# A change to a kernel

A Trainium2 kernel in raw Bass. Each change is traced through the code before it is run; then its result is given, and at the end why.

## The inputs

From the reference program:

~~~python
D_MODEL = 1024
BATCH = 1
SEQ = 512
DEPTH = 2
N_MEM = 256
EPS = 1e-6
HEAD_DIM = 128
RET_HEADS = D_MODEL // (2 * HEAD_DIM)
RET_DK = HEAD_DIM
RET_DV = HEAD_DIM
RET_CHUNK = 128
ROPE_BASE = 10000.0
HG_HEADS = D_MODEL // (2 * HEAD_DIM)
HG_DK = HEAD_DIM
HG_DV = HEAD_DIM
HG_CHUNK = 64
F_FLOOR = 1e-6
DSA_HEADS = D_MODEL // HEAD_DIM
DSA_HD = HEAD_DIM
DSA_BRANCHES = ((128, 1), (512, 4), (2048, 16))
DSA_BLOCK = 128
REL_BUCKETS = 32
REL_MAX_DIST = 2048
XA_HEADS = 4
XA_HD = D_MODEL // XA_HEADS
D_FF = ((8 * D_MODEL // 3 + 127) // 128) * 128
CONV_W = 3
N_EVEN = (DEPTH + 1) // 2
N_ODD = DEPTH // 2
EV_SIZES = (RET_HEADS * RET_DK, RET_HEADS * RET_DK, RET_HEADS * RET_DV, RET_HEADS * RET_DV,
            HG_HEADS * HG_DK, HG_HEADS * HG_DK, HG_HEADS * HG_DV, HG_HEADS * HG_DV)
EV_IN = sum(EV_SIZES)
EV_OUT = RET_HEADS * RET_DV + HG_HEADS * HG_DV
OD_IN = 3 * DSA_HEADS * DSA_HD
OD_OUT = DSA_HEADS * DSA_HD
HEAD_DIM_2 = 64
D_ATTN = D_MODEL // 2
def setup_inputs(seed=0):
    out = dict(first_inputs(seed))
    for name, value in second_inputs(seed + 1).items():
        if name != "x":
            out[name + "_2"] = value
    return out
def setup_inputs(seed=0):
    import zlib
    import numpy as np
    out = dict(_drawn_inputs(seed))
    spreads = {}
    factors = {'ev_ret_norm_g': 3.48,
     'ev_hg_norm_g': 3.3,
     'od_q_norm_g': 8.0,
     'od_k_norm_g': 8.0,
     'xa_norm_g': 8.0,
     'xa_mem_norm_g': 6.813,
     'xa_q_norm_g': 8.0,
     'xa_k_norm_g': 8.0,
     'ffn_conv_b': 4.454,
     'q_norm_g_2': 21.444,
     'k_norm_g_2': 8.0,
     'norm_ffn_g_2': 3.242,
     'pool_scale_2': 3.101}
    for name, (base, spread) in spreads.items():
        noise = np.random.default_rng([zlib.crc32(name.encode()), seed]).standard_normal(out[name].shape)
        drawn = base * np.exp(spread * noise) if base else spread * noise
        out[name] = jnp.asarray(drawn.astype(out[name].dtype))
    for name, factor in factors.items():
        out[name] = (out[name] * factor).astype(out[name].dtype)
    return out
~~~

## The kernel

This version passes the check below. Parts that the changes do not touch are left out, as marked.

~~~python
import contextlib
import math
import numpy as np
import concourse.bass as bass
from concourse import mybir
F32 = mybir.dt.float32
F32R = mybir.dt.float32r
I32 = mybir.dt.int32
ALU = mybir.AluOpType
ACT = mybir.ActivationFunctionType
AX = mybir.AxisListType
P = 128
S = 512
M = 256
D = 1024
KT = D // P
ST = S // P
# ... lines 18 to 21 left out
UNIT = 2048
P1 = {}
for _name, _n in (("mix", KT), ("xa", KT), ("mem", KT), ("xq", 2), ("xk", 2), ("ffn", KT),
                  ("cw", 3 * FT), ("cb", FT)):
    P1[_name] = (sum(n for _, n in P1.values()), _n)
P1_N = sum(n for _, n in P1.values())
PX = {}
for _name, _n in (("ret", 4), ("hg", 4), ("lb", 12), ("oq", 1), ("ok", 1)):
    PX[_name] = (sum(n for _, n in PX.values()), _n)
PX_N = sum(n for _, n in PX.values())
P2 = {}
for _name, _n in (("mix", KT), ("q", 1), ("k", 1), ("cw", 6), ("ps", KT), ("ffn", KT)):
    P2[_name] = (sum(n for _, n in P2.values()), _n)
P2_N = sum(n for _, n in P2.values())
UNITS_1 = (70, 66)
UNITS_2 = 64
N_UNITS = sum(UNITS_1) + 2 * UNITS_2
JOBS_1 = (68, 66)
# ... lines 40 to 45 stand in the diff
HG_BLOCK = 4
def fox_row(r):
    return 2 * (r // 8) + r % 2, r % 8 // 2
E_W = 640
# ... lines 50 to 90 left out
        self.base, self.off = 0, 0
# ... lines 92 to 103 left out
        self.job = Pos()
        self.unit = Pos()
# ... lines 106 to 118 left out
        self.pv = Pos()
# ... lines 120 to 130 left out
        before = {k: (pos.base, pos.off) for k, pos in self.all.items()}
# ... lines 132 to 136 left out
        for k, (base, off) in before.items():
# ... lines 138 to 142 left out
        before = {k: (pos.base, pos.off) for k, pos in self.all.items()}
# ... lines 144 to 150 left out
def program(nc, a, out, scratch):
    ctx = contextlib.ExitStack()
    with ctx:
        WS_T = 44
        base = (nc.sbuf_base + 31) // 32 * 32
        ws = ctx.enter_context(nc.sbuf_tensor("ws", [P, WS_T, S], F32))
        assert nc.sbuf_base - base == WS_T * S * 4
        wsr = nc.alloc_sbuf_tensor_at("wsr", [P, WS_T, S], F32R, offset=base)
        def sb(name, shape, dt=F32):
            return ctx.enter_context(nc.sbuf_tensor(name, shape, dt))
        def sem(name):
            return ctx.enter_context(nc.semaphore(name))
# ... lines 163 to 165 left out
        raw = sb("raw", [P, 2, UNIT])
        wH = sb("wH", [P, 2, UNIT], F32R)
        wL = sb("wL", [P, 2, UNIT], F32R)
# ... lines 169 to 199 left out
        G = ctx.enter_context(nc.psum_tensor("G", [P, 4, S], F32))
        psS = ctx.enter_context(nc.psum_tensor("psS", [P, 2, S], F32))
        psT = ctx.enter_context(nc.psum_tensor("psT", [P, 2, S], F32))
        st = psS[:, 0, 0:64]
        QR, KR, V0, RG, SD, GQ, KEY, CUM, GI, GG, DEC, RST = 0, 4, 8, 12, 16, 19, 23, 27, 31, 35, 39, 43
        ROT = 16
        OS, XC, OS2 = QR, KR, KEY
        ZA, ZB, DD, SX2, SX1, RO = 8, 35, 0, 12, 16, 39
        KX, MV, XQ, XP, XPT = 12, 16, 20, 28, 32
        MEMT, MH, ML = (4, 24), (0, 28), (8, 32)
        XOL, XOH = 0, 36
        OQ, OK, OV, OE, OP, OPT = 0, 8, 16, 24, 32, 36
        FQ, FK, FV, FP, CDEC, FNC, FPT, CX, CB, CC, PX_, PINV, PL = 0, 4, 8, 12, 42, 16, 24, 32, 34, 36, 38, 40, 42
        MG, GATE, MGH, MGL = 8, 16, 24, 32
        rb_pair = rbt.unsqueeze(1).to_broadcast([P, 2, S])
        def blocks(t, half):
# ... lines 216 to 221 left out
        at = 0
        for half in (8, 16, 32, 64, 128):
            n = S // half
            sums[half] = ws[:, SD + 2, at:at + 4 * n].rearrange("p (h n) -> p h n", h=4)
            at += 4 * n
# ... lines 227 to 231 left out
        xv = flat(MV, 4).rearrange("p (t c) -> p t c", c=D)
# ... lines 233 to 242 left out
        raw_in = [sem("raw_in0"), sem("raw_in1")]
        wh_ready, wl_ready = sem("wh_ready"), sem("wl_ready")
        job_done, job_free, piece_done = sem("job_done"), sem("job_free"), sem("piece_done")
        act_read = sem("act_read")
        sq_ready, sq_used = sem("sq_ready"), sem("sq_used")
        ms_ready, rs_ready = sem("ms_ready"), sem("rs_ready")
# ... lines 249 to 252 left out
        s_done, mx_ready, p_exp, p_ready = sem("s_done"), sem("mx_ready"), sem("p_exp"), sem("p_ready")
# ... lines 254 to 300 left out
        def _(sp):
            half = UNIT // 2
            def load_x(m):
                sp.dma_start(x[:, 2 * m:2 * m + 2, :], a["x"][:, 2 * m:2 * m + 2, :]).then_inc(x_in[m], 16)
            sp.dma_start(par1[:], a["par1"]).then_inc(g_in, 16)
            load_x(0)
            sp.dma_start(raw[:, 0, 0:half], a["units"][0][:, 0:half]).then_inc(half_in, 16)
            load_x(1)
            sp.dma_start(raw[:, 0, half:UNIT], a["units"][0][:, half:UNIT]).then_inc(raw_in[0], 16)
            load_x(2)
            load_x(3)
            sp.dma_start(raw[:, 1, :], a["units"][1]).then_inc(raw_in[1], 16)
# ... lines 313 to 325 stand in the diff
                    if n == 5:
                        sp.wait_ge(c_ready, l + 1)
                        sp.dma_start(scratch[:, 0:S], ws[0:8, CDEC, :]).then_inc(c_out, 16)
                        sp.wait_ge(c_out, l * 16 + 16)
                        for part, (h0, h1) in enumerate(((0, 2), (2, 8))):
                            sp.dma_start(ws[:, FNC + h0:FNC + h1, :],
                                         scratch[h0:h1, 0:S].unsqueeze(0).to_broadcast([P, h1 - h0, S]))\
                                .then_inc(c_in[part], 16)
                    sp.wait_ge(wl_ready, first + (n - 1))
                    sp.dma_start(raw[:, n % 2, :], a["units"][first + of]).then_inc(raw_in[n % 2], 16)
                with sp.Fori(len(ORDER_2) // 2, UNITS_2 // 2) as i:
                    for j in range(2):
                        sp.wait_ge(wl_ready, first + i * 2 + (j - 1))
                        sp.dma_start(raw[:, j, :], a["units"][first + i * 2 + j]).then_inc(raw_in[j], 16)
            for m in range(3):
                sp.wait_ge(job_free, JOBS_ALL - 1 + m)
                sp.dma_start(out[:, 2 * m:2 * m + 2, :], x[:, 2 * m:2 * m + 2, :]).then_inc(out_done, 16)
            sp.wait_ge(tile_out, 1)
            sp.dma_start(out[:, 6, :], x[:, 6, :]).then_inc(out_done, 16)
            sp.wait_ge(tile_out, 2)
            sp.dma_start(out[:, 7, :], x[:, 7, :]).then_inc(out_done, 16)
            sp.wait_ge(out_done, 80)
        @block.tensor
        def _(pe):
            c = Counts(pe)
            def take_unit():
                pe.wait_ge(wl_ready, c.unit.v + 1)
            def take_job():
                pe.wait_ge(job_free, c.job.v + 1)
            def end_job(mm):
                mm.then_inc(job_done, 1)
                c.job.off += 1
            def passes(o, w0, w1, op, k, cols, first, last, swap=False, u=None):
                u = c.unit.p if u is None else u
                for n, (w, h) in enumerate(((wH, op[0]), (wH, op[1]), (wL, op[0]))):
                    wt, mv = w[:, u, w0:w1], h[:, k, cols]
                    mm = pe.matmul(o, mv if swap else wt, wt if swap else mv,
                                   start=first and n == 0, stop=last and n == 2)
                return mm
# ... lines 365 to 390 left out
            def stats(kind, m, ntt=ST, npairs=4, st=st, added=None):
                if m == 0:
                    wait(pe, ms_ready, c.stat.v)
# ... lines 394 to 418 left out
            def total():
                pe.wait_ge(sum_ready, c.sm.v + 1)
                wait(pe, ms_ready, c.stat.v)
# ... lines 422 to 440 left out
            def last_tiles(op, pieces):
# ... lines 442 to 444 left out
                for t in range(2):
                    for n in (1, 2):
                        if t == 0:
                            pe.wait_ge(wl_ready, c.unit.v + n + 1)
# ... lines 449 to 479 left out
            def first_jobs(spread_out=True, halves_in=False):
                def first(k):
                    if halves_in and k == 4:
                        take_unit()
# ... lines 484 to 489 left out
                if halves_in:
                    pe.wait_ge(w0_ready, 1)
                    take_job()
                    end_job(two_tiles(h_op, range(KT), operand=first))
                    c.unit.off += 1
                else:
# ... lines 496 to 502 stand in the diff
                for s_ in range(rows + PV_LAG):
                    if s_ < rows:
                        if s_ == 12:
                            pe.wait_ge(last_ready, l + 1)
                            pe.wait_ge(job_free, last_query)
                        wait(pe, scores_read, c.row.v + (s_ - 1))
# ... lines 509 to 514 stand in the diff
                        wait(pe, pt_ready, c.row.v + (r - 1))
                        for kt in range(nk(r)):
                            mm = pe.transpose(psT[:, r % 2, kt * P:kt * P + P], probs(r)[:, kt * P:kt * P + P],
                                              ident[:])
                        mm.then_inc(t_done, 1)
                    r = s_ - PV_LAG
                    if r >= 0:
                        pe.wait_ge(pt_ready, c.row.v + (r + 1))
                        if r == 0:
                            pe.wait_ge(ms_ready, keys_read + 4)
                        if r % (ST * per_job) == 0:
                            take_job()
                        mm = pv(r // ST, r % ST)
                        if r % (ST * per_job) == ST * per_job - 1:
                            end_job(mm)
                c.row.off += rows
                c.lay.off += 1
            h_op, a_op = (hH, hL), (aH, aL)
            m_ops = [(mH[l], mL[l]) for l in range(2)]
# ... lines 534 to 557 left out
            def bias_rows(part):
                if part == 0:
                    pe.wait_ge(b33_in, 32)
                    pe.wait_ge(b33_mask, 1)
                    pe.wait_ge(ms_ready, c.stat.v)
# ... lines 563 to 570 left out
            for l in range(2):
                if l == 0:
# ... lines 573 to 647 left out
                    for lev in range(8):
                        for h in range(4):
# ... lines 650 to 655 left out
                            if n == 0:
                                pe.wait_ge(ms_ready, c.stat.v)
# ... lines 658 to 703 left out
                    def out_part(n, ks):
                        for k in ks:
                            if k == 0:
                                pe.wait_ge(wl_ready, unit0 + n + 1)
# ... lines 708 to 726 left out
                else:
# ... lines 728 to 751 left out
                    values = c.job.off
                    out0 = values + 6
                    def out_tiles(t, kts):
                        for k in kts:
                            if t == 0:
                                pe.wait_ge(pv_free, c.pv.v + k + 1)
# ... lines 758 to 766 left out
                    def fill(s_):
                        if s_ in FILL_V2:
                            value_quarter(FILL_V2.index(s_))
                        elif s_ in FILL_V3:
                            value_quarter(FILL_V3.index(s_))
                        elif s_ in FILL_O:
                            n = FILL_O.index(s_)
                            if n == 0:
                                take_unit()
                            out_tiles(n % 2, range(n // 2 * 3, n // 2 * 3 + 3))
# ... lines 777 to 781 left out
                    def score(r):
# ... lines 783 to 786 left out
                    pe.wait_ge(ms_ready, c.stat.v)
                    for s_ in range(32 + PV_LAG):
                        if s_ < 32:
                            wait(pe, mx_ready, c.row.v + (s_ - 1))
                            score(s_).then_inc(s_done, 1)
# ... lines 792 to 801 left out
                        if r >= 0:
                            h, qt = r // ST, r % ST
                            pe.wait_ge(pt_ready, c.row.v + (r + 1))
                            if qt == 0:
                                pe.wait_ge(job_free, values + 2 + 2 * (h // 2))
                                if h > 1:
                                    pe.wait_ge(pv_free, c.pv.v + h - 1)
                            for kt in range(qt + 1):
                                mm = pe.matmul(G[:, 1 + 2 * (h % 2), qt * P:qt * P + P], ov[:, kt, h * P:h * P + P],
                                               opt[:, h % 2, kt, qt * P:qt * P + P], start=(kt == 0), stop=(kt == qt))
                            if qt == ST - 1:
                                mm.then_inc(pv_done, 1)
                    c.row.off += 32
                    c.lay.off += 1
                    residual(od_op, mem=True, begun=(begun,))
# ... lines 817 to 823 stand in the diff
                        token_major(m_ops[l], ntt=2)
                    if j == 0:
                        total()
                    if j == 1:
# ... lines 828 to 830 left out
                keys_read = c.stat.v
                for j in range(4):
                    plain(h_op, operand=normed if j == 0 else None)
                    spread(w=M)
                    if j:
                        pe.wait_ge(ms_ready, c.stat.v)
                        stats("pair", j - 1, npairs=j, st=st if j < 3 else G[:, c.job.p * 2, :],
                              added=7 * l + 4 + j)
                c.nrm.off += 8
                def score(r):
                    h, qt = r // ST, r % ST
                    for t in range(2):
                        mm = pe.matmul(psS[:, r % 2, 0:M], ws[:, XQ + 2 * h + t, qt * P:qt * P + P],
                                       kx[:, 2 * h + t, :], start=(t == 0), stop=(t == 1))
                    return mm
                def pv(h, qt):
                    for t in range(2):
                        for kt in range(2):
                            mm = pe.matmul(G[:, c.job.p * 2 + t, qt * P:qt * P + P],
# ... lines 850 to 856 stand in the diff
                first_jobs()
                stats("half", 0, npairs=1)
                pe.wait_ge(fw_ready, c.lay.v - 2)
                take_job()
                for k in range(KT):
                    for n, (w, h) in enumerate(((fH, hH), (fH, hL), (fL, hH))):
                        mm = pe.matmul(G[:, c.job.p * 2, :], w[:, k * 8:k * 8 + P], h[:, k, :],
                                       start=(k == 0 and n == 0), stop=(k == KT - 1 and n == 2))
                end_job(mm)
                stats("half", 0, npairs=1)
                def token(tt, o):
                    for k in range(KT):
                        mm = passes(o, k * 256, k * 256 + 256, h_op, k, slice(tt * P, tt * P + P),
                                    k == 0, k == KT - 1, swap=True)
# ... lines 871 to 903 left out
                def key_norm():
                    pe.wait_ge(ms_ready, c.stat.v)
                    spread(o=G[:, 3, :], pair=True)
                def fill(s_):
                    if 12 <= s_ < 16:
                        value_quarter(s_ % 4)
                    elif s_ < 36:
                        quarter(s_ % 4)
                    if s_ == 5:
                        pe.wait_ge(job_free, before + 2)
                        stats("half", 0, npairs=1, st=G[:, 3, :])
                    elif s_ == 9:
                        key_norm()
                    elif s_ == 11:
                        pe.wait_ge(kn_read, (c.lay.v - 2) * 2 - 1)
                        key_norm()
                    elif s_ == 13:
                        pe.wait_ge(pv_free, c.pv.v + 1)
                        stats("half", 0, npairs=1, st=G[:, 1, :])
                def score(r):
# ... lines 924 to 938 left out
                pe.wait_ge(ms_ready, c.stat.v)
                before = c.job.v
                for d in range(16 + 2):
                    if d < 16:
# ... lines 943 to 948 left out
                        for r in (2 * d, 2 * d + 1):
                            score(r).then_inc(s_done, 1)
# ... lines 951 to 960 left out
                    if d == 7:
                        values = c.job.v + 2
                    r = 2 * d - 4
                    if r >= 0:
# ... lines 965 to 967 left out
                        elif r == 16:
                            pe.wait_ge(job_free, values)
                            pe.wait_ge(ms_ready, c.stat.v)
                        elif r == 24:
                            pe.wait_ge(pv_free, c.pv.v + 2)
# ... lines 973 to 978 left out
                for n in range(2):
                    pe.wait_ge(pv_free, c.pv.v - 1 + n)
# ... lines 981 to 1020 left out
        def _(act):
            c = Counts(act, act_chain)
            activation = nc.scalar.activation
            def split(done=job_done, count=None):
                g = c.unit
                act.wait_ge(raw_in[g.p], (g.base + (g.off - g.p)) * 8 + 16)
                if count is not None:
                    act.wait_ge(done, count)
                activation(wH[:, g.p, :], raw[:, g.p, :], ACT.Copy).then_inc(wh_ready, 1)
                g.off += 1
            def step(read=None, unit=True):
                act.wait_ge(job_done, c.job.v + 1)
                g = G[:, c.job.p * 2:c.job.p * 2 + 2, :]
                if read:
                    read(g)
                c.job.off += 1
                if unit:
                    split(job_done, c.job.v)
# ... lines 1039 to 1042 left out
            def store(dst, func):
                def read(g):
                    activation(dst, g, func).then_inc(act_read, 1)
                    c.ar.off += 1
                return read
# ... lines 1048 to 1053 left out
            def residual(pieces=False, mem=None, gain=None, begun=False, final=False):
# ... lines 1055 to 1058 left out
                for jj in range(4):
# ... lines 1060 to 1064 left out
                    if final:
                        if jj < 3:
                            c.job.off += 1
                            act.wait_ge(job_done, c.job.v)
# ... lines 1069 to 1077 left out
                    split(job_done, c.job.v)
                    if mem is not None and jj == 1:
                        heads([mH[mem][:, k, :] for k in range(KT)], M)
            def attention(rows, nk, probs, exp, copy, out_h, per_job, between=None):
                n_out = 0
                def out():
                    nonlocal n_out
                    step(store(out_h(n_out), ACT.Copy), unit=False)
                    n_out += 1
                for s_ in range(rows + LAG):
                    if s_ < rows:
                        act.wait_ge(mx_ready, c.row.v + (s_ + 1))
                        exp(s_).then_inc(p_exp, 1)
                    r = s_ - LAG
# ... lines 1092 to 1099 stand in the diff
                out()
                c.row.off += rows
                c.lay.off += 1
            def exp_plain(r, p_):
                return activation(p_, p_, ACT.Exp, bias=mxt[:, r % 4:r % 4 + 1], accum_out=den[:, r % 4:r % 4 + 1])
            def copy_rows(pt, at=lambda r: (r // ST, r % ST), n=None):
                def copy(r):
                    h, qt = at(r)
# ... lines 1108 to 1147 left out
            activation(wH[:, 0, 0:half], raw[:, 0, 0:half], ACT.Copy).then_inc(w0_round, 1)
# ... lines 1149 to 1151 left out
            act.wait_ge(raw_in[0], 16)
            activation(wH[:, 0, half:UNIT], raw[:, 0, half:UNIT], ACT.Copy).then_inc(wh_ready, 1)
# ... lines 1154 to 1175 left out
            for l in range(2):
# ... lines 1177 to 1224 left out
                else:
# ... lines 1226 to 1231 left out
                    probs = lambda r: ws[:, OP + r % 4, 0:(r % ST + 1) * P]
# ... lines 1233 to 1237 left out
                    def head_out(h):
                        act.wait_ge(pv_done, c.pv.v + h + 1)
                        activation(wsr[:, OQ + h, :], G[:, 1 + 2 * (h % 2), :], ACT.Copy).then_inc(pvh_ready, 1)
                    value_half(0)
                    for s_ in range(32 + LAG):
                        if s_ < 32:
                            act.wait_ge(mx_ready, c.row.v + (s_ + 1))
                            exp_plain(s_, probs(s_)).then_inc(p_exp, 1)
# ... lines 1246 to 1259 left out
                            head_out((s_ - 9) // 4)
                    head_out(7)
                    c.row.off += 32
# ... lines 1263 to 1269 stand in the diff
                for j in range(4):
                    step(square, unit=j < 3)
                    if j == 2:
                        activation(tick[:, 2 + l:3 + l], neghalf[:], ACT.Exp)
                xprobs = lambda r: ws[:, XP + r % 4, 0:M]
# ... lines 1275 to 1282 stand in the diff
                act.dma_start(ws[:, PINV:PINV + 2, :], a["pool_inv"].rearrange("p (a b) -> p a b", b=S))\
                    .then_inc(pinv_in, 16)
                act.dma_start(fwr[:], a["units"][bass.ds(l * UNITS_2 + (sum(UNITS_1) + 10), 1)]
                              .rearrange("u p (k c) -> p (u k) c", c=P)[:, 0:KT, 0:8]).then_inc(fw_in, 16)
# ... lines 1287 to 1295 left out
                def half_square(t):
                    act.wait_ge(job_done, c.job.v + 1)
                    if t == 0:
                        wait(act, sq_used, c.sq.v - 1)
                        activation(sq[:, c.sq.p, 0, :], G[:, c.job.p * 2, :], ACT.Square).then_inc(act_read, 1)
                        c.ar.off += 1
                    else:
                        activation(sq[:, c.sq.p, 1, :], G[:, c.job.p * 2, :], ACT.Square).then_inc(sq_ready, 1)
# ... lines 1304 to 1307 left out
                def fill(s_):
                    if s_ in (2, 6):
                        half_square(0)
                    elif s_ in (4, 8):
                        half_square(1)
                    elif s_ >= 10 and s_ % 4 == 2:
                        c.job.off += 1
                    elif s_ >= 12 and s_ % 4 == 0:
                        c.job.off += 1
                        split(job_done, c.job.v)
                    elif s_ == 33:
                        half_gate(0)
# ... lines 1320 to 1323 left out
                probs = lambda r: ws[:, FP + r % 4, 0:(fox_row(r)[1] + 1) * P]
                def pool_heads():
                    act.wait_ge(pd_ready, (c.lay.v - 2) * 2)
                    activation(wsr[0:64, PX_:PX_ + 2, :], sq[0:64, 0], ACT.Copy)
                    activation(wsr[64:P, PX_:PX_ + 2, :], sq[64:P, 1], ACT.Copy).then_inc(pdh_ready, 1)
                copy = copy_rows(fpt, fox_row)
                def heads_out(m):
                    act.wait_ge(pv_done, c.pv.v + 1)
                    activation(wsr[:, FQ + m, :], G[:, 1 + 2 * (m % 2), :], ACT.Copy).then_inc(pvh_ready, 1)
                    c.pv.off += 1
                for d in range(16 + 3):
                    if d < 16:
                        for r in (2 * d, 2 * d + 1):
                            act.wait_ge(mx_ready, c.row.v + (r + 1))
                            exp_plain(r, probs(r)).then_inc(p_exp, 1)
# ... lines 1339 to 1362 left out
                activation(wsr[:, CC:CC + 2, :], ws[:, CX:CX + 2, :], ACT.Copy).then_inc(cvh_ready, 1)
# ... lines 1364 to 1367 left out
                for jj in range(4):
                    step(unit=jj % 2 == 1)
                    act.wait_ge(mg_ready, c.mg.v + (5 + jj))
                    activation(wsr[:, MGH + 2 * jj:MGH + 2 * jj + 2, :], ws[:, MG + 2 * jj:MG + 2 * jj + 2, :], ACT.Copy)\
# ... lines 1372 to 1377 left out
        def _(dve):
            c = Counts(dve, dve_chain)
            V = nc.vector
            def split():
                g = c.unit
                dve.wait_ge(wh_ready, g.v + 1)
# ... lines 1384 to 1389 stand in the diff
                    dve.wait_ge(act_read, c.ar.v + 1)
                    c.ar.off += 1
                g = G[:, c.job.p * 2:c.job.p * 2 + 2, :]
                if read:
                    read(g)
                else:
                    dve.wait_ge(job_free, c.job.v + 2)
                    V.memset(tick[:, 0:1], 0.0).then_inc(job_free, 1)
                c.job.off += 1
                if unit:
                    split()
            def store(dst, form=lambda g: g, mul=None):
                def read(g):
                    if mul is None:
                        V.tensor_copy(dst, form(g)).then_inc(job_free, 1)
                    else:
                        V.tensor_scalar(dst, form(g), mul, None, ALU.mult).then_inc(job_free, 1)
                return read
# ... lines 1408 to 1413 left out
            def rstd(pairs, cols, count):
                c.sq.off += pairs
                dve.wait_ge(sq_used, c.sq.v)
                V.tensor_scalar(ms[:, 0:cols], st[:, 0:cols], 1.0 / count, EPS, ALU.mult, ALU.add).then_inc(ms_ready, 1)
# ... lines 1418 to 1434 left out
            def rstd_raw(pairs, dst, dup, count):
                n = 32 // (4 * dup)
                rows = lambda t: t[:, 0:32].rearrange("p (n c) -> p n c", n=n)
# ... lines 1438 to 1441 left out
                V.tensor_scalar(ms[:, 0:32], ms[:, 0:32], 1.0 / count, EPS, ALU.mult, ALU.add).then_inc(ms_ready, 1)
# ... lines 1443 to 1445 left out
            def rstd_part(at):
# ... lines 1447 to 1451 left out
                V.tensor_scalar(ms[:, 0:16], ms[:, 0:16], 1.0 / 64, EPS, ALU.mult, ALU.add).then_inc(ms_ready, 1)
# ... lines 1453 to 1471 left out
            def columns(first, n=ST):
                wait(dve, rb_ready, c.bc.v - 1)
                V.tensor_copy(wide[:, c.bc.p, 0:n], rsb[:, first:first + n]).then_inc(cols_ready, 1)
                c.bc.off += 1
            def column_pairs(first):
                wait(dve, rb_ready, c.bc.v - 1)
                V.tensor_copy(wide[:, c.bc.p, :].rearrange("p (n c) -> p n c", c=64),
                              rsb[:, first:first + 8].unsqueeze(2).to_broadcast([P, 8, 64])).then_inc(cols_ready, 1)
# ... lines 1480 to 1488 left out
            def half_step(read, unit=False):
                dve.wait_ge(job_done, c.job.v + 1)
                read(G[:, c.job.p * 2, :]).then_inc(job_free, 1)
# ... lines 1492 to 1494 left out
            def last_tiles():
                split()
                for t in range(2):
                    dve.wait_ge(tile_done, t + 1)
                    V.tensor_tensor(x[:, 6 + t, :], x[:, 6 + t, :], G[:, c.job.p * 2 + t, :], ALU.add).then_inc(tile_out, 1)
            def residual(pieces=False, mem=None, gain=None, begun=False, final=False):
                for jj in range(4):
# ... lines 1502 to 1518 left out
                    if gain:
                        for k in (2 * jj, 2 * jj + 1):
                            dve.wait_ge(rh_ready, c.rw.v + 1)
                            V.scalar_tensor_tensor(hL[:, k, :], x[:, k, :], gain(k), hH[:, k, :].bitcast(F32),
                                                   ALU.mult, ALU.subtract).then_inc(rl_ready, 1)
# ... lines 1524 to 1533 left out
            def attention(rows, probs, row, out_h, out_l, per_job, between):
                n_out = 0
                def out():
                    nonlocal n_out
                    def tail(g):
                        V.tensor_tensor(out_l(n_out), g, out_h(n_out).bitcast(F32), ALU.subtract).then_inc(job_free, 1)
                    step(tail, unit=False, act_too=True)
                    n_out += 1
                for s_ in range(rows + 2):
                    if s_ < rows:
                        dve.wait_ge(s_done, c.row.v + (s_ + 1))
                        row(s_)
                    r = s_ - 1
                    if 0 <= r < rows:
                        dve.wait_ge(p_exp, c.row.v + (r + 1))
                        c.link(V.reciprocal(rden[:, r % 4:r % 4 + 1], den[:, r % 4:r % 4 + 1]))
                        V.tensor_scalar(probs(r), probs(r), rden[:, r % 4:r % 4 + 1], None, ALU.mult).then_inc(p_ready, 1)
                    between(s_)
                    h = (s_ - PV_LAG) // ST - 1
                    if (s_ - PV_LAG) % ST == 0 and h >= 0 and h % per_job == per_job - 1:
                        out()
                out()
                c.row.off += rows
                c.lay.off += 1
# ... lines 1558 to 1601 left out
            def bias_rows(part):
# ... lines 1603 to 1605 left out
                else:
# ... lines 1607 to 1612 left out
                    V.tensor_tensor(bb, bb, bm.unsqueeze(1).to_broadcast([8, 3, E_W]), ALU.subtract).then_inc(bias_sub, 1)
            m4, lb, oml = lbt[:, 12:16], lbt[:, 16:20], lbt[:, 20:24]
            def bounds():
                c.link(V.tensor_tensor(m4, colx("lb", 0, 4), colx("lb", 4, 4), ALU.max))
                c.link(V.tensor_tensor(m4, m4, colx("lb", 8, 4), ALU.max))
                V.tensor_tensor(lbt[:, 0:12].rearrange("p (r h) -> p r h", r=3),
                                colx("lb", 0, 12).rearrange("p (r h) -> p r h", r=3),
                                m4.unsqueeze(1).to_broadcast([P, 3, 4]), ALU.subtract).then_inc(lb_sub, 1)
# ... lines 1621 to 1638 left out
            def low(m):
                dve.wait_ge(x_in[m], 16)
                for k in (2 * m, 2 * m + 1):
                    dve.wait_ge(rh_ready, c.rw.v + 1)
                    V.scalar_tensor_tensor(hL[:, k, :], x[:, k, :], col1(0, "mix", k), hH[:, k, :].bitcast(F32),
                                           ALU.mult, ALU.subtract).then_inc(rl_ready, 1)
# ... lines 1645 to 1652 left out
            dve.wait_ge(wh_ready, 1)
            V.tensor_tensor(wL[:, 0, half:UNIT], raw[:, 0, half:UNIT], wH[:, 0, half:UNIT].bitcast(F32), ALU.subtract)\
                .then_inc(wl_ready, 1)
# ... lines 1656 to 1670 left out
            for l in range(2):
                if l == 0:
# ... lines 1673 to 1763 left out
                    def head_norm(src, gain, gate, to=None):
                        rstd(2, 16, P)
                        first = c.bc.off
# ... lines 1767 to 1779 left out
                    first = c.bc.off
# ... lines 1781 to 1785 left out
                    for h in range(4):
# ... lines 1787 to 1789 left out
                        dve.wait_ge(rb_ready, first + h + 1)
# ... lines 1791 to 1802 left out
                    for h in range(4):
                        dve.wait_ge(hz_ready, h + 1)
                        V.tensor_tensor(ws[:, KEY + h, :].rearrange("p (n l) -> p n l", l=4),
                                        ws[:, ZB + h, :].rearrange("p (n l) -> p n l", l=4),
# ... lines 1807 to 1821 stand in the diff
                        f0, f1 = pair[:, :, 0:1], pair[:, :, 1:2]
                        n = S // (2 * half)
                        if half == 128:
                            k0, q1, f0, f1, n = k0[:, 0:1, :], q1[:, 1:2, :], f0[:, 1:2, :], f1[:, 0:1, :], 1
                        V.tensor_tensor(k0, k0, f1.to_broadcast([P, n, half]), ALU.mult)
# ... lines 1827 to 1861 left out
                else:
                    rstd(4, ST, D)
                    by_token(1)
                    for j in range(9):
                        if j < 4:
                            step(squared(j, store(ws[:, OK + 2 * j:OK + 2 * j + 2, :])))
                        elif j < 8:
                            if j == 4:
                                rstd_raw(4, rsb, 1, P)
                                first = c.bc.off
# ... lines 1872 to 1890 left out
                    probs = lambda r: ws[:, OP + r % 4, 0:(r % ST + 1) * P]
                    def row(r):
# ... lines 1893 to 1895 left out
                        row_max(r, probs(r)).then_inc(mx_ready, 1)
# ... lines 1897 to 1904 left out
                    def head_out(h):
                        dve.wait_ge(pvh_ready, c.pv.v + h + 1)
                        V.tensor_tensor(wsr[:, OK + h, :], G[:, 1 + 2 * (h % 2), :], wsr[:, OQ + h, :].bitcast(F32),
                                        ALU.subtract).then_inc(pv_free, 1)
                    value_half(1, 0)
                    for s_ in range(32 + 2):
# ... lines 1911 to 1914 left out
                        if 0 <= r < 32:
                            dve.wait_ge(p_exp, c.row.v + (r + 1))
# ... lines 1917 to 1921 left out
                        elif s_ == 3:
                            split()
                        for j, at in ((2, FILL_V2), (3, FILL_V3)):
                            if s_ == at[1] + 1:
                                value_half(j, 0)
                            elif s_ == at[3] + 1:
                                value_half(j, 1)
                            elif s_ == at[3] + 3:
                                split()
# ... lines 1931 to 1933 left out
                    c.row.off += 32
                    c.lay.off += 1
                    c.pv.off += 8
# ... lines 1937 to 1952 stand in the diff
                        norm(lambda k: x[:, k, :], lambda k: col1(l, "xa", k), tiles=range(2 * j - 2, 2 * j))
                rstd(4, 8, 256)
                first = c.bc.off
# ... lines 1956 to 1963 left out
                def key_scale(j):
                    return V.tensor_tensor(kx[:, 2 * j:2 * j + 2, :], kx[:, 2 * j:2 * j + 2, :],
                                           psT[:, (first + j) % 2, 0:M].unsqueeze(1).to_broadcast([P, 2, M]), ALU.mult)
                def query_norm(j):
                    dve.wait_ge(sq_used, c.sq.v + j + 1)
                    at = st if j < 2 else G[:, pv_slot * 2 + j - 2, :]
                    V.tensor_scalar(ms[:, 4 * j:4 * j + 4], at[:, 4 * j:4 * j + 4], 1.0 / 256, EPS, ALU.mult, ALU.add)\
                        .then_inc(ms_ready, 1)
# ... lines 1972 to 1984 left out
                def row(r):
                    if r % 4 == 0:
                        dve.wait_ge(rs_ready, norms + r // 4 + 1)
                    c.link(row_max(r, psS[:, r % 2, 0:M]))
                    V.tensor_tensor(mxt[:, r % 4:r % 4 + 1], mxt[:, r % 4:r % 4 + 1], rsq[:, r:r + 1], ALU.mult)\
                        .then_inc(mx_ready, 1)
                def between(s_):
                    if s_ == 0:
                        dve.wait_ge(rb_ready, c.bc.v)
                        key_scale(3).then_inc(last_ready, 1)
                    elif s_ == 1:
                        query_norm(2)
                    elif s_ == 2:
                        step(queries(3), unit=False)
                    elif s_ == 3:
                        query_norm(3)
# ... lines 2001 to 2006 stand in the diff
                if l == 0:
                    ffn(0, lambda k: col1(1, "mix", k))
                else:
                    ffn(1, lambda k: col2("mix", k), lambda: second_gains(par2[:, 0:1, :], fb[:, 0:1]))
            for l in c.layers(2, chain=CHAIN_2, **LAYER):
# ... lines 2012 to 2014 left out
                step(squared(0, store(ws[:, FK:FK + 2, :])))
# ... lines 2016 to 2020 left out
                V.tensor_tensor(fL[:, 0:64], fw, fH[:, 0:64].bitcast(F32), ALU.subtract).then_inc(fw_ready, 1)
# ... lines 2022 to 2046 left out
                probs = lambda r: ws[:, FP + r % 4, 0:(fox_row(r)[1] + 1) * P]
                def row(r):
# ... lines 2049 to 2057 left out
                    row_max(r, probs(r)).then_inc(mx_ready, 1)
                def half(read, unit=False):
                    dve.wait_ge(job_done, c.job.v + 1)
                    read(G[:, c.job.p * 2, :]).then_inc(job_free, 1)
# ... lines 2062 to 2084 left out
                def half_keys(t):
                    k_ = ws[:, FK + 2 + t, :]
                    dve.wait_ge(rb_ready, c.bc.v)
                    V.tensor_tensor(k_, k_, G[:, 3, :], ALU.mult).then_inc(kn_read, 1)
                def fill(s_):
                    if s_ == 2:
                        half_raw(0, ws[:, FK + 2, :])
                    elif s_ == 4:
                        half_raw(1, ws[:, FK + 3, :])
                    elif s_ == 6:
                        rstd_part(G[:, 3, :])
                        half_raw(0, ws[:, FQ + 2, :], gqk[:, 5:6])
                    elif s_ == 8:
                        rstd_part_scaled(rsb[:, 0:16])
                        column_pairs(0)
                        half_raw(1, ws[:, FQ + 3, :], gqk[:, 5:6])
                    elif s_ == 10:
                        half_keys(0)
                        half_scaled(0, PX_)
                        column_pairs(8)
                    elif s_ == 12:
                        half_keys(1)
                        half_scaled(1, PX_)
                    elif s_ == 15:
                        rstd_part_scaled(rsq[:, 16:32])
                    elif s_ in (17, 19, 21, 23, 25, 27):
                        pooled((s_ - 17) // 2)
                    elif s_ in (14, 16):
                        half_values((s_ - 14) // 2)
                    elif s_ in (18, 20):
                        half_scaled((s_ - 18) // 2, CX)
                    elif s_ in (22, 24):
                        half_scaled((s_ - 22) // 2, CB)
                    elif s_ in (26, 28):
                        half_scaled((s_ - 26) // 2, CC)
                    elif s_ in (30, 32, 34, 36):
                        n = (s_ - 30) // 2
                        half_scaled(n % 2, GATE + n // 2 * 2)
                def heads_out(m):
                    dve.wait_ge(pv_done, c.pv.v + 1)
                    dve.wait_ge(pvh_ready, c.pv.v + 1)
                    V.tensor_tensor(wsr[:, FK + m, :], G[:, 1 + 2 * (m % 2), :], wsr[:, FQ + m, :].bitcast(F32),
                                    ALU.subtract).then_inc(pv_free, 1)
# ... lines 2128 to 2133 left out
                def pooled(n):
# ... lines 2135 to 2143 left out
                    else:
                        t, rows, widths = ((pa, lo, (2, 8)), (pb, hi, (4, 16)))[n - 4]
# ... lines 2146 to 2158 left out
                for d in range(16 + 3):
# ... lines 2160 to 2165 left out
                    if d < 16:
                        for r in (2 * d, 2 * d + 1):
                            dve.wait_ge(p_exp, c.row.v + (r + 1))
# ... lines 2169 to 2235 left out
        def _(pool):
# ... lines 2237 to 2246 left out
            def rstd(dst, cols, at=0):
                pool.wait_ge(ms_ready, c.stat.v + 1)
# ... lines 2249 to 2251 left out
            def tails(oH, oL, w=S, src=None):
                for k in range(len(oH)):
                    pool.wait_ge(nh_ready, c.nrm.v + 1)
                    W.tensor_tensor(oL[k], src(k) if src else tn[:, k % 2, 0:w], oH[k].bitcast(F32), ALU.subtract).then_inc(nl_ready, 1)
# ... lines 2256 to 2262 left out
            def ffn():
                with c.repeat(FT // 2, hd=1) as i:
                    pool.wait_ge(ffn_h, c.hd.v + 1)
                    W.tensor_tensor(aL[:, bass.ds(i * 2, 2), :], sq[:, 1], aH[:, bass.ds(i * 2, 2), :].bitcast(F32),
                                    ALU.subtract).then_inc(ffn_ready, 1)
# ... lines 2268 to 2333 left out
def kernel(**inputs):
# ... lines 2335 to 2337 left out
    units = []
# ... lines 2339 to 2383 left out
~~~

## The check

Each version is built for the chip and then run in the instruction-level simulator with its race detector on. The run must end, and the outputs must be finite and agree with the reference within bounds. A version can fail by a data race, a semaphore race, a deadlock, NaN or inf, wrong values, a read of memory that it has not written, or a refusal by the build. The simulator fills memory that was never written with NaN and refuses most reads of bytes that still belong to an earlier tile. The race detector takes semaphore waits and drains, with what follows from them, as order. Queue order serves between TensorE's matmuls and transposes, except in the row-tile case below; on another engine it does not order a compute instruction's write after an earlier compute instruction's read, whatever the distance. It also counts as data races, when nothing orders them, two engines on one PSUM bank and 32-partition quadrant, reads included; two matmuls from different row tiles of one tiling mode into one bank and quadrant; and two Pool instructions in which different Q7 cores both read or both write the same 16 partitions, the cores being counted from each operand's start partition. A wait on an engine's compute instruction covers its earlier compute instructions. Most reads of SBUF or PSUM bytes last written under another tensor's name are refused, padding included.

## Change 1, to the kernel above

~~~diff
--- before.py
+++ after.py
@@ -40,6 +40,9 @@
 JOBS_2 = 72
 FILL_V2, FILL_V3, FILL_O = (0, 1, 2, 3), (6, 9, 12, 15), (19, 23, 30, 33)
 ORDER_1 = (0, 1, 2, 3, 4, 5, 10, 11, 8, 9, 6, 7, 12, 13, 14, 15)
+def _behind(order, first):
+    return order[:first + 7] + order[first + 8:first + 12] + order[first + 7:first + 8] + order[first + 12:]
+LOADS_1 = _behind(_behind(ORDER_1 + tuple(range(len(ORDER_1), sum(UNITS_1))), 20), UNITS_1[0] + 16)
 ORDER_2 = (0, 2, 4, 1, 3, 9, 5, 6, 7, 8, 11, 12, 13, 14, 10, 15)
 LAG = 3
 PV_LAG = 5
@@ -313,13 +316,9 @@
             for dst, s_ in ((parx[:], a["parx"]), (par2[:], a["par2"]), (fb[:], a["fb"]),
                             (causal[:], a["causal"]), (hmask[:], a["hg_masks"])):
                 sp.dma_start(dst, s_).then_inc(par_in, 16)
-            for n in range(2, len(ORDER_1)):
+            for n in range(2, sum(UNITS_1)):
                 sp.wait_ge(wl_ready, n - 1)
-                sp.dma_start(raw[:, n % 2, :], a["units"][ORDER_1[n]]).then_inc(raw_in[n % 2], 16)
-            with sp.Fori(len(ORDER_1) // 2, sum(UNITS_1) // 2) as i:
-                for j in range(2):
-                    sp.wait_ge(wl_ready, i * 2 + (j - 1))
-                    sp.dma_start(raw[:, j, :], a["units"][i * 2 + j]).then_inc(raw_in[j], 16)
+                sp.dma_start(raw[:, n % 2, :], a["units"][LOADS_1[n]]).then_inc(raw_in[n % 2], 16)
             for l in range(2):
                 first = l * UNITS_2 + sum(UNITS_1)
                 for n, of in enumerate(ORDER_2):
@@ -496,7 +495,7 @@
                     plain(h_op, operand=first)
                 c.rw.off += 8
                 plain(h_op, operand=second)
-            def attention(rows, nk, probs, score, pv, per_job, scores_read, l, keys_read):
+            def attention(rows, nk, probs, score, pv, per_job, scores_read, l, keys_read, fill):
                 pe.wait_ge(kv_ready, c.lay.v + 1)
                 pe.wait_ge(ms_ready, keys_read + 2)
                 last_query = c.job.v + 2
@@ -509,6 +508,7 @@
                         score(s_).then_inc(s_done, 1)
                     if s_ == 1:
                         stats("pair", 3, st=G[:, c.job.p * 2 + 1, :])
+                    fill(s_)
                     r = s_ - LAG
                     if 0 <= r < rows:
                         pe.wait_ge(p_ready, c.row.v + (r + 1))
@@ -817,7 +817,7 @@
                     c.pv.off += 8
                 pe.wait_ge(nl_ready, c.nrm.v + 8)
                 c.nrm.off += 8
-                for j in range(8):
+                for j in range(7):
                     if j < 4:
                         plain(m_ops[l], w=M)
                     else:
@@ -850,7 +850,21 @@
                                            xv[:, kt, h * 256 + t * P:h * 256 + t * P + P],
                                            xpt[:, h % 2, kt, qt * P:qt * P + P], start=(kt == 0), stop=(kt == 1))
                     return mm
-                attention(16, lambda r: 2, lambda r: ws[:, XP + r % 4, 0:M], score, pv, 1, p_exp, l, keys_read)
+                def last_values(s_):
+                    if s_ == 2:
+                        pe.wait_ge(ms_ready, keys_read + 3)
+                        take_unit()
+                        take_job()
+                    if 2 <= s_ <= 5:
+                        tt, k0 = (s_ - 2) // 2, (s_ - 2) % 2 * 4
+                        for k in range(k0, k0 + 4):
+                            mm = passes(G[:, c.job.p * 2, tt * 256:tt * 256 + 256], k * 256, k * 256 + 256, m_ops[l], k,
+                                        slice(tt * P, tt * P + P), k == 0, k == KT - 1, swap=True)
+                        if s_ == 5:
+                            end_job(mm)
+                            c.unit.off += 1
+                attention(16, lambda r: 2, lambda r: ws[:, XP + r % 4, 0:M], score, pv, 1, p_exp, l, keys_read,
+                          last_values)
                 residual(xo_op, operand=stored(c.job.off))
                 ffn()
             for l in c.layers(2, **LAYER):
@@ -1092,8 +1106,8 @@
                     if r >= 0:
                         act.wait_ge(t_done, c.row.v + (r + 1))
                         copy(r).then_inc(pt_ready, 1)
-                    if between and s_ == 3:
-                        between()
+                    if s_ in (3, 7):
+                        between(s_)
                     h = (s_ - PV_LAG) // ST - 1
                     if (s_ - PV_LAG) % ST == 0 and h >= 0 and h % per_job == per_job - 1:
                         out()
@@ -1263,7 +1277,7 @@
                     c.lay.off += 1
                     c.pv.off += 8
                 residual(mem=l, begun=l == 1)
-                for j in range(8):
+                for j in range(7):
                     step((lambda g: square(g[:, :, 0:M], M)) if j < 4 else None)
                     if 1 <= j <= 4:
                         heads(h_tiles[2 * j - 2:2 * j])
@@ -1275,8 +1289,12 @@
                 def exp(r):
                     return activation(xprobs(r), psS[:, r % 2, 0:M], ACT.Exp, bias=mxt[:, r % 4:r % 4 + 1],
                                       scale=rsq[:, r:r + 1], accum_out=den[:, r % 4:r % 4 + 1])
+                def between(s_):
+                    if s_ == 7:
+                        c.job.off += 1
+                    split(job_done, c.job.v)
                 attention(16, None, xprobs, exp, copy_rows(xpt, n=2),
-                          lambda m: wsr[:, XOH + 2 * m:XOH + 2 * m + 2, :], 1, lambda: split(job_done, c.job.v))
+                          lambda m: wsr[:, XOH + 2 * m:XOH + 2 * m + 2, :], 1, between)
                 residual(gain=lambda k: col1(l, "ffn", k))
                 ffn(l, (lambda k: col1(1, "mix", k)) if l == 0 else (lambda k: col2("mix", k)))
             for l in c.layers(2, chain=2, **LAYER):
@@ -1384,6 +1402,15 @@
                 V.tensor_tensor(wL[:, g.p, :], raw[:, g.p, :], wH[:, g.p, :].bitcast(F32), ALU.subtract)\
                     .then_inc(wl_ready, 1)
                 g.off += 1
+            def split_part(q):
+                g = c.unit
+                if q == 0:
+                    dve.wait_ge(wh_ready, g.v + 1)
+                at = slice(q * 512, q * 512 + 512)
+                ins = V.tensor_tensor(wL[:, g.p, at], raw[:, g.p, at], wH[:, g.p, at].bitcast(F32), ALU.subtract)
+                if q == 3:
+                    ins.then_inc(wl_ready, 1)
+                    g.off += 1
             def step(read=None, unit=True, act_too=False):
                 dve.wait_ge(job_done, c.job.v + 1)
                 if act_too:
@@ -1807,15 +1834,6 @@
                                         sums[4][:, h, :].unsqueeze(2).to_broadcast([P, S // 4, 4]), ALU.mult)\
                             .then_inc(hz_ready, 1)
                     step(inputs(1), unit=False)
-                    def split_part(q):
-                        g = c.unit
-                        if q == 0:
-                            dve.wait_ge(wh_ready, g.v + 1)
-                        at = slice(q * 512, q * 512 + 512)
-                        ins = V.tensor_tensor(wL[:, g.p, at], raw[:, g.p, at], wH[:, g.p, at].bitcast(F32), ALU.subtract)
-                        if q == 3:
-                            ins.then_inc(wl_ready, 1)
-                            g.off += 1
                     def grow(h, half):
                         k0, q1 = blocks(ws[:, KEY + h, :], half)[0], blocks(ws[:, ZA + h, :], half)[1]
                         pair = sums[half][:, h, :].rearrange("p (n two) -> p n two", two=2)
@@ -1937,16 +1955,17 @@
                 residual(mem=l, begun=l == 1)
                 rstd(4, ST, D)
                 columns(0)
+                def values(j):
+                    return store(xv[:, :, j * 256:j * 256 + 256], lambda g: g[:, 0, :].rearrange("p (b c) -> p b c", c=256))
                 def add_pair(j, w):
                     dve.wait_ge(sq_ready, c.sq.v + j + 1)
                     s2 = sq[:, (c.sq.off + j) % 2]
                     V.tensor_tensor(s2[:, 0, 0:w], s2[:, 0, 0:w], s2[:, 1, 0:w], ALU.add).then_inc(pair_ready, 1)
-                for j in range(8):
+                for j in range(7):
                     if j < 4:
                         step(squared(j, store(kx[:, 2 * j:2 * j + 2, :], lambda g: g[:, :, 0:M])))
                     else:
-                        step(store(xv[:, :, (j - 4) * 256:(j - 4) * 256 + 256],
-                                   lambda g: g[:, 0, :].rearrange("p (b c) -> p b c", c=256)))
+                        step(values(j - 4))
                     if j < 4:
                         add_pair(j, M)
                     if 1 <= j <= 4:
@@ -2001,6 +2020,10 @@
                     elif s_ == 4:
                         split()
                         c.sq.off += 4
+                    elif s_ == 7:
+                        step(values(3), unit=False)
+                    elif 8 <= s_ < 12:
+                        split_part(s_ - 8)
                 attention(16, xprobs, row, lambda m: wsr[:, XOH + 2 * m:XOH + 2 * m + 2, :],
                           lambda m: wsr[:, XOL + 2 * m:XOL + 2 * m + 2, :], 1, between)
                 residual(gain=lambda k: col1(l, "ffn", k))
~~~

### Trace

1. Hunks in order.
   - `LOADS_1`: the load order of 136 units, with one unit per layer moved back.
   - SP: one unrolled load loop into `raw[:, n % 2]`, replacing a loop plus `Fori`.
   - PE `attention`: a `fill` argument, called after the score and stats of each `s_`.
   - PE memory loop: `range(8)` becomes `range(7)`.
   - PE `last_values`: job and unit for the fourth value block, in `G[:, c.job.p * 2]`, reading `m_ops[l]` at `s_` 2 to 5.
   - ACT: `between(s_)` at 3 and 7; memory loop 7; one extra `split`.
   - DVE: `split_part` moved outward; `values(j)`; loop 7; `step(values(3), unit=False)` at 7; `split_part` at 8 to 11.

2. Load order. `_behind(order, 20)` keeps 0..26, then 28..31, then 27, then 32 onward. Layer 0 uses 16 + 4 units before the memory loop, so unit 27 is its eighth. The second call, at 70 + 16 = 86, moves unit 93 behind 94..97. Length stays 136. For n = 2 the wait is `wl_ready` >= 1, for n = 135 it is 134; the old dynamic loop with `i * 2 + (j - 1)` equals n - 1 too. The order agrees with PE: seven memory units, four queries, then the last value unit.

3. Does weight splitting keep pace? Let query 3 use unit U. ACT splits U+1 in `step(square, unit=j < 3)` at j = 2, so the value unit exists before attention. At `s_ == 3` ACT splits U+2 after `job_done` N, query 3's slot. At 7 it does `c.job.off += 1` and splits U+3 after N+1, which is the value job. DVE follows with `split()` at 4 and four parts of 512 columns at 8..11, incrementing `wl_ready` once. The unit counts match.

4. Do jobs and G banks agree? N jobs precede attention (one fewer than before), so the slot parity flips. The value job is N, in bank 2p; the stats at `s_ == 1` go to bank 2p+1. Stats of the first three pairs were put in bank 2p at j = 3, and DVE reads them in `query_norm(2)` at its `s_` 1. `pe.wait_ge(ms_ready, keys_read + 3)` holds the value matmuls until that read is over. The definition of `pv_slot` is left out; it is taken as the slot of the next job.

5. The first pv job is N+1 in the other slot, begun at `s_ == 5` after `end_job`. ACT adds its skipped job at 7, before `out()` at 9; DVE steps job N at 7, before its own `out()` at 9. Head 1 is job N+2, whose `take_job` needs `job_free` >= N+3, so job N is read by then. Head 3's pv, which needs the new `xv` columns 768..1023, comes at `s_` 17 behind still larger counts. The late `xv` write is therefore in time. No cycle appears: the value job waits on `query_norm(2)` and query 2's free, both earlier on DVE.

6. What do the delayed matmuls read? `m_ops[l]` is `(mH[l], mL[l])`, and the printed offsets are `MH, ML = (0, 28), (8, 32)` in `ws` slots of 512 columns. Eight tiles of M = 256 columns take four slots: 28..31 for `mH[1]`, 32..35 for `mL[1]`. Attention uses `XP, XPT = 28, 32`. The old code finished every read of `m_ops` before attention started; now the reads run inside it.

7. Layer 0 first. `mH[0]` is 0..3 and `mL[0]` is 8..11. `KX` 12, `MV` 16, `XQ` 20..27, `XP` 28..31 and `XPT` 32..35 miss both. `XOL = 0` meets `mH[0]`, but DVE writes it in `tail` after `job_done` of head 0, a PE instruction after the value job's last one. The Trainium skill's TensorE page says matmuls complete in program order, so that increment covers the value reads. Layer 0 stands.

8. Layer 1, by hand.
   - PE `s_ = 0` scores row 0; ACT `exp(0)` writes `ws[:, 28, 0:256]`, which is `mH[1]` tile k = 0.
   - At `s_ = 2` PE waits `p_exp` at row + 1 before `score(2)`, so that write has landed. DVE has also rescaled the same bytes as `probs(0)` before it issues `query_norm(2)`, for which PE waits through `ms_ready`.
   - Then `passes(..., k = 0)` reads `mH[1]` tile 0: it finds row 0's probabilities.

   This is ordered, so it happens on every schedule.

9. Under which name? `tails` uses `oH[k].bitcast(F32)`, so the memory heads are F32R; the F32R array over these bytes is `wsr`, allocated at the base of `ws`. The exact definition of `mH` is left out. `exp` and the rescale write through `ws` (`xprobs = lambda r: ws[:, XP + r % 4, 0:M]`). The matmul therefore reads bytes last written under another tensor's name, which the check refuses.

10. Is there a race as well? `exp(1)` writes `ws[:, 29, 0:256]`, tile k = 2, after `mx_ready` of row 1. PE at `s_ = 2` knows only `p_exp` of row 0, and DVE too has waited only for row 0's `p_exp` when it issues `query_norm(2)`, whose `ms_ready` PE waits for, so k = 2 is unordered against `exp(1)`. It is met after the k = 0 matmul. Later, `copy_rows(xpt)` at ACT `s_ = 3` also overwrites slot 32 onward while k = 4..7 and the second token half still need `mL[1]`.

11. Remaining places. `split_part` moved to the outer scope has the same body, and its earlier callers still find it. `values(3)` copies F32 PSUM on DVE, as the other three do. The only call to PE's `attention` passes `fill`.

12. Weighing. Counts, slots and semaphores close. The fault is lifetime: the second layer's memory operand shares slots 28..35 with the probabilities. The first thing met is the ordered k = 0 read of overwritten bytes, now belonging to `ws`; the unordered `exp(1)` against k = 2 follows, and wrong values would come only after both. The forecast is a refused read of another tensor's data, with a data race as the nearest alternative.

Verdict before the run: it reads memory that it has not written, or goes out of bounds (chance of passing: 4 in 100).

### Result

The version read memory that it had not written, or went out of bounds.

~~~text
RuntimeError: Attempt to read data for sbuf tensor wsr_49 (id: 7) accessed memory that's potentially conflicting with
  - ws (line 159, 
~~~

## Trying a fix

Steps 6, 8 and 9 found this. The message names `wsr_49` as read and `ws`, line 159, as owner; it is cut there. This repair keeps `mH[1]` and `mL[1]` off `XP` and `XPT` until the value job ends; 36..43 becomes `XOH` only after `job_done` of head 0.

~~~diff
--- before.py
+++ after.py
@@ -210,5 +210,5 @@
         ZA, ZB, DD, SX2, SX1, RO = 8, 35, 0, 12, 16, 39
         KX, MV, XQ, XP, XPT = 12, 16, 20, 28, 32
-        MEMT, MH, ML = (4, 24), (0, 28), (8, 32)
+        MEMT, MH, ML = (4, 24), (0, 36), (8, 40)
         XOL, XOH = 0, 36
         OQ, OK, OV, OE, OP, OPT = 0, 8, 16, 24, 32, 36
~~~

Slots 36..43 miss `OQ`, `OK`, `KX`, `MV`, `XQ`, `XP` and `XPT`. ACT writes the memory heads after `head_out(7)` has waited for the last reads of `OPT`, and Pool follows those heads. `XOH` is stored only behind the value job. No count or total changes. The remaining risks are a left-out user of 36..43 in layer 1, or a left-out `pv_slot` that does not follow the flipped parity; both look unlikely. Chance of passing: 82 in 100.

The patched version passed the check.

The run confirms that layer 1's memory heads can stand at slots 36 to 43 through the moved value job; the patched version was not run on a chip. The patch cures the fault and adds no order. It gives up no overlap and no part of the change. The forecast's order of ACT and Pool on the memory heads rests partly on left-out lines, and the pass does not prove it line by line.

## Why change 1 failed

An operand's bytes must stay untouched until its last read. The change moves the last reads of `m_ops[l]` into cross-attention, which writes its probabilities into layer 1's operand slots. In the kernel before the change all eight memory jobs ended before any score, so `exp` could not come earlier. A chip would multiply probabilities as memory: harm, by the code's order (not run).

The trace in hindsight. The forecast was right. Step 8 decided it: row 0's ordered `exp` and rescale precede the k = 0 read.

Step 10 is partly false: "while k = 4..7 and the second token half still need `mL[1]`". The first half's k = 4..7 are issued in `fill(3)`, before row 0's transposes, whose `t_done` the `copy(0)` awaits; only the second half, at `s_` 4 and 5, remains. Nor does a copy reach bytes still needed, going by the `xpt` columns that `pv` reads (the body of `copy` is left out): `copy(0)` writes columns 0:128 of slots 32 and 33, the first token half of tiles 0 and 2, already read, and each later copy follows the reads of the bytes it overwrites. The race of `exp(1)` with k = 2 recounts as stated (not run); the patched version has neither overlap.

Step 9 inferred the name `wsr` with the definition of `mH` left out; the message confirms a `wsr` read against `ws`, but gives neither slot nor layer. Step 4 guessed `pv_slot`, and the later pass supports that guess without proving it. Step 4 is also wrong that stats of "the first three pairs were put in bank 2p at j = 3": by `st=st if j < 3 else G[:, c.job.p * 2, :]`, pairs 0 and 1 went to `st` at j = 1 and 2, and only pair 2 went to bank 2p, which is what `query_norm(2)` reads; its conclusion stands.

To carry over. When a job is moved into a later phase, list every buffer its operands occupy, for each layer's offsets, against what that phase writes. An overlap is safe where the write is ordered after the last read, as that of `XOL` on `mH[0]` is in layer 0; that of `XP` on `mH[1]` in layer 1 was not.
